# A change to a kernel

A Trainium2 kernel in raw Bass. Each change is traced through the code before it is run; then its result is given, and at the end why.

## The inputs

From the reference program:

~~~python
D_MODEL = 2048
BATCH = 1
SEQ = 256
DEPTH = 1
CHUNK = 64
N_META = 16
LEFT_PAD = CHUNK - N_META
Q_BLOCK = 128
MLA_HEADS = 16
Q_LORA = 512
KV_LORA = 512
QK_NOPE = 128
QK_ROPE = 64
V_HEAD = 128
MLA_WIDTH = MLA_HEADS * V_HEAD
MLA_SCALE = (QK_NOPE + QK_ROPE) ** -0.5
RET_HEADS = 8
RET_DK = 256
RET_DV = 256
RET_WIDTH = RET_HEADS * RET_DV
ROPE_BASE = 10000.0
IN_SIZES = (Q_LORA, KV_LORA, QK_ROPE, RET_HEADS * RET_DK, RET_HEADS * RET_DK, RET_WIDTH, RET_WIDTH, D_MODEL, D_MODEL)
IN_WIDTH = sum(IN_SIZES)
N_GROUPS = 4
EXPERTS_PER_GROUP = 8
N_EXPERTS = N_GROUPS * EXPERTS_PER_GROUP
TOP_K = 2
D_FF_EXPERT = 512
MOE_BLOCK = 128
ALPHA = (2.0 * DEPTH) ** 0.25
BETA = (8.0 * DEPTH) ** -0.25
LN_EPS = 1e-5
kernel_name = 'hybrid_mla_retention_hmoe_deepnorm'
_drawn_inputs = setup_inputs
def setup_inputs(seed: int = 0) -> dict:
    key = jax.random.key(seed)
    ks = jax.random.split(key, 24)
    f32 = jnp.float32
    def nrm(k, shape, scale):
        return jax.random.normal(k, shape, f32) * scale
    return {
        'x': nrm(ks[0], (BATCH, SEQ, D_MODEL), 1.0),
        'meta': nrm(ks[1], (N_META, D_MODEL), 1.0),
        'ln_in_g': 1.0 + nrm(ks[2], (D_MODEL,), 0.02),
        'ln_in_b': nrm(ks[3], (D_MODEL,), 0.02),
        'w_in': nrm(ks[4], (DEPTH, D_MODEL, IN_WIDTH), D_MODEL ** -0.5),
        'w_uq': nrm(ks[5], (DEPTH, Q_LORA, MLA_HEADS * (QK_NOPE + QK_ROPE)), Q_LORA ** -0.5),
        'w_ukv': nrm(ks[6], (DEPTH, KV_LORA, MLA_HEADS * (QK_NOPE + V_HEAD)), KV_LORA ** -0.5),
        'cq_g': 1.0 + nrm(ks[7], (DEPTH, Q_LORA), 0.02),
        'ckv_g': 1.0 + nrm(ks[8], (DEPTH, KV_LORA), 0.02),
        'ret_gn_g': 1.0 + nrm(ks[9], (DEPTH, RET_WIDTH), 0.02),
        'w_pa': nrm(ks[10], (DEPTH, MLA_WIDTH, D_MODEL), BETA * MLA_WIDTH ** -0.5),
        'w_pb': nrm(ks[11], (DEPTH, RET_WIDTH, D_MODEL), BETA * RET_WIDTH ** -0.5),
        'w_out': nrm(ks[12], (DEPTH, D_MODEL, D_MODEL), BETA * D_MODEL ** -0.5),
        'ln1_g': 1.0 + nrm(ks[13], (DEPTH, D_MODEL), 0.02),
        'ln1_b': nrm(ks[14], (DEPTH, D_MODEL), 0.02),
        'w_group': nrm(ks[15], (DEPTH, D_MODEL, N_GROUPS), D_MODEL ** -0.5),
        'b_group': nrm(ks[16], (DEPTH, N_GROUPS), 0.01),
        'w_expert': nrm(ks[17], (DEPTH, D_MODEL, N_EXPERTS), D_MODEL ** -0.5),
        'b_expert': nrm(ks[18], (DEPTH, N_EXPERTS), 0.01),
        'w1': nrm(ks[19], (DEPTH, N_EXPERTS, D_MODEL, D_FF_EXPERT), D_MODEL ** -0.5),
        'w3': nrm(ks[20], (DEPTH, N_EXPERTS, D_MODEL, D_FF_EXPERT), D_MODEL ** -0.5),
        'w2': nrm(ks[21], (DEPTH, N_EXPERTS, D_FF_EXPERT, D_MODEL), BETA * D_FF_EXPERT ** -0.5),
        'ln2_g': 1.0 + nrm(ks[22], (DEPTH, D_MODEL), 0.02),
        'ln2_b': nrm(ks[23], (DEPTH, D_MODEL), 0.02),
    }
def setup_inputs(seed=0):
    import zlib
    import numpy as np
    out = dict(_drawn_inputs(seed))
    spreads = {}
    factors = {'w_uq': 2.671,
     'cq_g': 8.0,
     'ckv_g': 8.0,
     'ret_gn_g': 32.166,
     'b_expert': 16.603,
     'ln2_g': 22.495,
     'ln2_b': 22.981,
     'b_group': 40.806}
    for name, (base, spread) in spreads.items():
        noise = np.random.default_rng([zlib.crc32(name.encode()), seed]).standard_normal(out[name].shape)
        drawn = base * np.exp(spread * noise) if base else spread * noise
        out[name] = __import__('jax').numpy.asarray(drawn.astype(out[name].dtype))
    for name, factor in factors.items():
        out[name] = (out[name] * factor).astype(out[name].dtype)
    return out
~~~

## The kernel

This version passes the check below. Parts that the changes do not touch are left out, as marked.

~~~python
from contextlib import ExitStack
import concourse.bass as bass
from concourse import mybir
F32 = mybir.dt.float32
F32R = mybir.dt.float32r
I32 = mybir.dt.int32
U32 = mybir.dt.uint32
ALU = mybir.AluOpType
ACT = mybir.ActivationFunctionType
AXX = mybir.AxisListType.X
P = 128
D_MODEL = 2048
KD = D_MODEL // P
# ... lines 14 to 38 left out
U = 2048
# ... lines 40 to 42 left out
HELD = 4
# ... lines 44 to 54 left out
def need(eng, sem, value):
    if not isinstance(value, int) or value > 0:
# ... lines 57 to 69 left out
def moe_trunk(nc, ins, out):
# ... lines 71 to 73 left out
    def place(name, shape, at, dtype=F32):
        size = 4
        for s in shape[1:]:
            size *= s
        assert base + at + size <= end, (name, base + at + size, end)
        return nc.alloc_sbuf_tensor_at(name, shape, dtype, offset=base + at)
    def sem(name):
        return ctx.enter_context(nc.semaphore(name))
    with ctx:
# ... lines 83 to 89 left out
        xin = place("xin", [P, TT, D_MODEL], 133120)
        xme = place("xme", [N_META, D_MODEL], 149504)
        mrg = place("mrg", [P, TT, D_MODEL], 165888)
# ... lines 93 to 130 left out
        st = place("st", [P, 2, 3 * P], R0 + 6144)
# ... lines 132 to 161 left out
        xr = place("xr", [P, TT, D_MODEL], 98304)
        gr = place("gr", [P, 2, D_MODEL], 114688)
# ... lines 164 to 230 left out
        s_mth = sem("s_mth")
        s_mtl = sem("s_mtl")
        w_in, w_uq, w_ukv = ins["w_in"][0], ins["w_uq"][0], ins["w_ukv"][0]
        w_pa, w_pb, w_out = ins["w_pa"][0], ins["w_pb"][0], ins["w_out"][0]
        def rows(w, u, c0, width=512):
            return w[512 * u:512 * (u + 1), bass.ds(c0, width)].rearrange("(k p) n -> p k n", p=P)
        def unit_view(t, slot, width=512):
            return t[:, slot, 0:4 * width].rearrange("p (k n) -> p k n", k=4)
        CONSTS = [(lng[:, :], ins["ln_in_g"]), (lnb[:, :], ins["ln_in_b"]), (ones[:, :], ins["ones"])]
        LATE = [(cg[:, 0, :], ins["cq_g"]), (cg[:, 1, :], ins["ckv_g"]), (rot[:, :], ins["rot"]),
                (cos_a[:, :], ins["cos_a"]), (sin_a[:, :], ins["sin_a"]), (cos_b[:, :], ins["cos_b"]),
                (sin_b[:, :], ins["sin_b"]), (gng[:, :], ins["ret_gn_g"])]
# ... lines 243 to 249 stand in the diff
        RING_AT = (32768, 49152, 0, 16384, 114688, 163840)
        raw2 = [place(f"raw2_{i}", [P, 2, U], at) for i, at in enumerate(RING_AT)]
        wl2 = [place(f"wl2_{i}", [P, 2, U], at, F32R) for i, at in enumerate(RING_AT)]
        wh2 = place("wh2", [P, HELD, U], 65536, F32R)
        xs = place("xs", [P, TT, KD, P], 98304)
        xg = place("xg", [P, 2, KD, 2, 2 * SLOTS], 131072, F32R)
        yt = place("yt", [P, KD, SEQ], 115712)
        hx = place("hx", [P, KF, 2 * SLOTS], 180224, F32R)
        yall = place("yall", [P, D_MODEL], 196608)
        ln1g = place("ln1g", [P, D_MODEL], 191488)
        ln1b = place("ln1b", [P, D_MODEL], 183296)
        wr = place("wr", [P, KD, N_GROUPS + N_EXP], 199680)
        g1t = place("g1t", [P, KD], 201984)
        b1t = place("b1t", [P, KD], 202048)
        lgt = place("lgt", [N_GROUPS + N_EXP, SEQ], 199680)
        gwr = place("gwr", [P, KD, N_GROUPS + N_EXP], 202112)
        wsum = place("wsum", [P, 2, N_GROUPS + N_EXP], 204416)
        wsumb = place("wsumb", [P, 2, N_GROUPS + N_EXP], K0 + 3968)
        lraw = place("lraw", [P, TT, N_GROUPS + N_EXP], K0 + 4256)
        negmu = place("negmu", [P, TT], K0 + 4576)
        yrow = place("yrow", [P, TT, 2, D_MODEL], RING_AT[0])
        acc = yrow[:, :, 0, :]
# ... lines 272 to 278 stand in the diff
        M0 = 183296
        ab = place("ab", [P, 2, FF], M0)
        sg = place("sg", [P, 4 * SLOTS], M0 + 4096)
        hv = place("hv", [P, KF, SLOTS], M0 + 5120)
        zeros = place("zeros", [P, 4 * SLOTS], 182272)
        pg = place("pg", [P, TT, 2 * SLOTS], M0 + 5120 + 1024)
        pd = place("pd", [P, TT, 2, 2 * SLOTS], M0 + 7168)
        wdc = place("wdc", [P, TT, 2, 2], M0 + 9216)
        wd = place("wd", [P, TT, N_EXP, 2], M0 + 9248)
        rk_ = place("rk_", [P, TT, N_EXP + 2], M0 + 9760)
        wt = place("wt", [P, TT, N_EXP], M0 + 10048)
        asg = place("asg", [P, TT, N_EXP], M0 + 10304)
        lg = place("lg", [P, TT, N_GROUPS + N_EXP], M0 + 10560)
# ... lines 292 to 302 left out
        before = place("before", [P, P], K0 + 3072)
# ... lines 304 to 313 left out
        gscr = nc.dram_tensor("gscr", (2, D_MODEL), F32).ap()
        xscr = nc.dram_tensor("xscr", (SEQ, D_MODEL), F32).ap()
        yscr = nc.dram_tensor("yscr", (SCRATCH_ROWS, D_MODEL), F32).ap()
# ... lines 317 to 330 left out
        s_back = sem("s_back")
# ... lines 332 to 343 left out
        s_wh2 = sem("s_wh2")
        s_wl2 = sem("s_wl2")
# ... lines 346 to 370 left out
        s_cmb = sem("s_cmb")
        s_yy = sem("s_yy")
        s_y = [sem(f"s_y{i}") for i in range(2 * TT)]
        s_ln2 = sem("s_ln2")
        s_fin = sem("s_fin")
        s_next = sem("s_next")
        s_l2 = sem("s_l2")
        s_acc = sem("s_acc")
        s_ln2b = sem("s_ln2b")
        s_sum = sem("s_sum")
        s_mean = sem("s_mean")
        s_sq2 = sem("s_sq2")
        s_res = sem("s_res")
# ... lines 384 to 394 stand in the diff
            return slice(SLOTS * (1 - par), SLOTS * (2 - par))
        def whole(turn, x):
            return x % 24 in XR
        def unit_no(turn, x):
            return 24 * turn + x if isinstance(turn, int) else None
        def raw_of(turn, x):
            return raw2[x % RING2 // 2][:, x % 2, :]
        def wl_of(turn, x):
            return wl2[x % RING2 // 2][:, x % 2, :]
        def landed2(eng, turn, x):
            eng.wait_ge(s_raw2[x % RING2 // LOAD2], 16 * (24 // RING2 * turn + x // RING2 + 1))
        def done(eng, turn, x):
            eng.wait_ge(s_used2, 24 * turn + x + 1)
# ... lines 408 to 418 left out
        def sync_experts(sp):
            def load(turn, x, to, src):
                n = unit_no(turn, x)
                if n is None or n >= RING2:
                    done(sp, turn, x + LOAD2 - 1 - RING2)
# ... lines 424 to 445 left out
            def pair(turn, p, first=False, last=False):
# ... lines 447 to 450 left out
                if first and isinstance(turn, int):
# ... lines 452 to 456 left out
                if last:
                    done(sp, turn, -5)
                    sp.dma_start(xb0[:, :, :].rearrange("q k p -> q (k p)"), xscr[0:P, :]).then_inc(s_back, 16)
                if last:
# ... lines 461 to 465 left out
            def one_round(turn, rounds):
# ... lines 467 to 469 left out
                pair(turn + PAIRS - 1, PAIRS - 1, last=True)
                down(turn + PAIRS - 1, 20, N_EXP - 1)
                sp.wait_ge(s_all, rounds)
                for t in range(TT):
                    for r in range(2):
                        if isinstance(turn, int):
                            done(sp, turn + PAIRS - 1, 12 + 2 * t + r)
                        sp.dma_start(yrow[:, t, r, :],
                                     yscr[SEQ * r + P * t:SEQ * r + P * (t + 1), :]).then_inc(s_y[2 * t + r], 16)
                if isinstance(turn, int):
                    done(sp, turn + PAIRS - 1, 17)
# ... lines 481 to 487 left out
            sp.dma_start(ln2g[:, :], ins["ln2_g"].broadcast_to([P, D_MODEL])).then_inc(s_ln2, 16)
            sp.dma_start(ln2b[:, :], ins["ln2_b"].broadcast_to([P, D_MODEL])).then_inc(s_ln2b, 16)
            rows_out = out[0].rearrange("(t p) d -> p t d", p=P)
            for i in range(2 * TT):
                sp.wait_ge(s_fin, i + 1)
                t, c = i // 2, slice(D_MODEL // 2 * (i % 2), D_MODEL // 2 * (i % 2 + 1))
                sp.dma_start(rows_out[:, t, c], acc[:, t, c]).then_inc(s_res, 16)
            sp.wait_ge(s_res, 16 * 2 * TT)
        def stage_constants(pool):
            pool.wait_ge(s_m, 9)
            for dst, src in ((ln1g[:, :], ins["ln1_g"].broadcast_to([P, D_MODEL])),
                             (ln1b[:, :], ins["ln1_b"].broadcast_to([P, D_MODEL])),
# ... lines 500 to 511 left out
        def pool_experts(pool):
            def scatter(filled, par):
                pool.wait_ge(s_h1, TT)
                pool.wait_ge(s_ye[par], filled)
                pool.indirect_dma_start(yscr[:, :], bass.IndirectOffsetOnAxis(dest[0:SLOTS, par:par + 1], 0),
                                        yall[own_rows(par), :], None, bounds_check=SCRATCH_ROWS - 1,
                                        oob_is_err=False).then_inc(s_scat[par], 16)
            def rows(n, turned=None):
                pool.wait_ge(s_xst, 16 * TT)
                if isinstance(n, int):
                    pool.wait_ge(s_noc, n)
                    pool.wait_ge(s_gt, GQ)
                else:
                    pool.wait_ge(s_turned, turned)
                pool.indirect_dma_start(xrows[:, :, :].rearrange("q k p -> q (k p)"), None, xscr[:, :],
                                        bass.IndirectOffsetOnAxis(rowno[:, 0:1], 0), bounds_check=SEQ - 1,
# ... lines 528 to 535 stand in the diff
            def rows_there(rounds):
                for par in range(2):
                    pool.wait_ge(s_scat[par], 16 * PAIRS * rounds - 16)
                if not isinstance(rounds, int):
                    pool.wait_ge(s_used2, 24 * PAIRS * rounds - 4)
                nc.gpsimd.tensor_tensor(marks[:, 5:6], half[:, 0:1], half[:, 0:1], ALU.mult).then_inc(s_all, 1)
                for r in range(2):
                    pool.wait_ge(s_y[2 + r], 16 * rounds)
                pool.wait_ge(s_yy, TT * rounds - 1)
                nc.gpsimd.tensor_tensor(acc[:, 1, :], acc[:, 1, :], yrow[:, 1, 1, :], ALU.add).then_inc(s_yy, 1)
            pairs(1, PAIRS)
            pool.wait_ge(s_nx, 1)
            more = pool.value_load(nxi[0:1, 0:1], min_val=0, max_val=ROUNDS - 1)
            rows_there(1)
            with pool.If(more > 0):
                with pool.Fori(0, more) as r:
                    pairs(PAIRS * (r + 1), PAIRS * (r + 2))
# ... lines 553 to 564 stand in the diff
                elif q == GQ - 1:
                    act.wait_ge(s_turned, g)
                else:
                    act.wait_ge(s_gt, (GQ - 1) * g + q + 2)
                nc.scalar.activation(xg[:, par, 4 * q:4 * q + 4, :, 0:SLOTS],
                                     ps[:, bank or 7 - q % 2, :].rearrange("p (k a s) -> p k a s", k=4, a=2),
                                     ACT.Copy).then_inc(s_xg, 1)
            def copy_up(turn, x, j, v):
                done(act, turn, x)
                need(act, s_hm, j)
                nc.scalar.activation(ab[:, v, :].rearrange("q (c p) -> q c p", c=KF),
                                     ps[:, v, :].rearrange("q (p c) -> q c p", c=KF),
                                     ACT.Copy).then_inc((s_ac, s_bc)[v], 1)
# ... lines 578 to 580 left out
            def outputs(turn, x, j, par, before_):
                done(act, turn, x)
                need(act, s_scat[par], 16 * before_)
                r = own_rows(par)
                nc.scalar.activation(yall[r, :].rearrange("p (b c) -> p b c", b=4), ps[r, 2:6, :],
                                     ACT.Copy, scale=wsc[r, par:par + 1]).then_inc(s_yc, 1)
            def last_outputs(turn):
                for c in range(2):
                    b = LAST_BANK[2 * c]
                    if c == 0:
                        done(act, turn, 23)
                        need(act, s_scat[1], 16 * turn)
                    h = slice(D_MODEL // 2 * c, D_MODEL // 2 * (c + 1))
                    r = own_rows(1)
                    nc.scalar.activation(yall[r, h].rearrange("p (b c) -> p b c", b=2), ps[r, b:b + 2, :],
                                         ACT.Copy, scale=wsc[r, 1:2]).then_inc((s_yh, s_yc)[c], 1)
            def pair(turn, par, first=False, early=None, last=False, rounds=None):
                for x in body(first):
                    k = step(x, first)
                    if k == 11:
# ... lines 601 to 608 stand in the diff
                        early()
                    if k == 0 and not first:
                        sigmoid(2 * turn - 1)
                    if k == 3:
                        copy_up(turn, x, 2 * turn, 0)
                    if k == 7 and not first:
                        outputs(turn, x, 2 * turn - 1, 1, turn - 1)
                    if k == 12 and not early:
                        sigmoid(2 * turn)
                    if k == 15:
                        copy_up(turn, x, 2 * turn + 1, 0)
                    if k == (23 if last else 19):
                        outputs(turn, x, 2 * turn, 0, turn)
                    if k == 23 and last:
                        act.wait_ge(s_back, 16 * rounds)
                        nc.scalar.activation(xn0[:, :].rearrange("q (p k) -> q k p", k=KD), xb0[:, :, :],
                                             ACT.Copy).then_inc(s_own[0], 1)
                    if k == 20 and last:
                        sigmoid(2 * turn + 1)
                    if k == 10 and last:
                        act.wait_ge(s_st, rounds)
                        nc.scalar.activation(selt[:, :], ps[:, 7, 0:SEQ], ACT.Copy, scale=1.0 / ALPHA).then_inc(s_stc, 1)
                    if k == 1 and last:
                        nc.scalar.activation(xn1[:, :].rearrange("q (p k) -> q k p", k=KD), xs[:, 1, :, :],
                                             ACT.Copy).then_inc(s_own[1], 1)
                    for q in range(GQ):
                        if k == (G_FIRST if first else G_AT)[q] and not last:
                            gathered(turn + 1, 1 - par, q)
            def one_round(turn, rounds, early=None):
                if not early:
                    for q in range(GQ):
                        gathered(turn, 0, q)
                    for x in range(HELD):
                        hi(turn, x)
                pair(turn, 0, first=True, early=early)
# ... lines 644 to 648 left out
                pair(turn + PAIRS - 1, 1, last=True, rounds=rounds)
# ... lines 650 to 655 left out
            for x in range(3):
                hi(0, x)
            act.wait_ge(s_lgt, 1)
            nc.scalar.activation(lgt[:, :], ps[0:N_GROUPS + N_EXP, 0, 0:SEQ], ACT.Copy).then_inc(s_lgc, 1)
            for t in range(TT):
                act.wait_ge(s_h1, t + 1)
                nc.scalar.activation(xs[:, t, :, :], mrg[:, t, :].rearrange("q (p k) -> q k p", k=KD),
                                     ACT.Copy).then_inc(s_xs, 1)
            hi(0, 3)
            for q in range(GQ):
                gathered(0, 0, q, FIRST_BANK[q])
            one_round(0, 1, early=weights_exp)
# ... lines 668 to 677 left out
        def vector_experts(dve, own):
# ... lines 679 to 684 left out
            dve.wait_ge(s_yt, 4)
            for t in range(TT):
                s = nc.vector.scalar_tensor_tensor(mrg[:, t, :], mrg[:, t, :], negmu[:, t:t + 1], ln1g[:, :],
                                                   ALU.add, ALU.mult)
            own.after(s)
            dve.wait_ge(s_rstd, 2 * RET_PAIRS + 4)
            def stream(t):
                nc.vector.scalar_tensor_tensor(mrg[:, t, :], mrg[:, t, :], rstd[:, t:t + 1], ln1b[:, :], ALU.mult,
                                               ALU.add).then_inc(s_h1, 1)
            def gathered_rest(g, par, q, bank=None):
                dve.wait_ge(s_xg, GQ * g + q + 1)
                k = slice(4 * q, 4 * q + 4)
                nc.vector.tensor_tensor(xg[:, par, k, :, SLOTS:2 * SLOTS],
# ... lines 698 to 705 stand in the diff
            def b3(v, n):
                return v.unsqueeze(2).broadcast_to([P, TT, n])
            def first_max(values, n, oh, tmp, top):
                own.after(nc.vector.tensor_reduce(top, values, AXX, ALU.max))
                own.after(nc.vector.tensor_tensor(tmp, values, b3(top, n), ALU.is_ge))
                own.after(nc.vector.scalar_tensor_tensor(tmp, tmp, -64.0, order[:, 0:n].unsqueeze(1).broadcast_to([P, TT, n]),
                                                         ALU.mult, ALU.add))
                own.after(nc.vector.tensor_reduce(top, tmp, AXX, ALU.min))
                own.after(nc.vector.tensor_tensor(oh, tmp, b3(top, n), ALU.is_equal))
            G, E = N_GROUPS, N_EXP
            dve.wait_ge(s_lg, 1)
            for t in range(TT):
                s = nc.vector.scalar_tensor_tensor(lraw[:, t, :], wsumb[:, 0, :], negmu[:, t:t + 1],
# ... lines 719 to 744 left out
            def gather_matrix(g, col):
                if isinstance(g, int) and g == 1:
# ... lines 747 to 761 left out
            for q in range(GQ):
                lo(0, q)
# ... lines 764 to 828 left out
            def last_rest(turn, rounds):
                for c in range(2):
                    dve.wait_ge((s_yh, s_yc)[c], (rounds, 2 * turn + 2)[c])
                    b = LAST_BANK[2 * c]
                    y = yall[own_rows(1), D_MODEL // 2 * c:D_MODEL // 2 * (c + 1)].rearrange("p (b c) -> p b c", b=2)
# ... lines 834 to 842 left out
            def pair(turn, p, par, first=False, early=None, last=False):
                for x in body(first):
                    k = step(x, first)
                    if k == (11 if first else 5):
                        select(turn, p)
                    if k == 1 and first:
                        gather_matrix(turn + 1, 2 * p + 2)
                    if k == 8 and first:
                        row_numbers(turn + 1, 3)
                        gather_matrix(turn + 2, 2 * p + 4)
                    if k == 20 and last:
                        product(2 * turn + 1, 1, turn)
                        hidden_split(2 * turn + 1, hx2)
# ... lines 856 to 863 stand in the diff
                        hidden(2 * turn - 1, 1, turn - 1)
                    if k == 1 and not first and not last:
                        gather_matrix(turn + 2, 2 * p + 4)
                    for q in range(GQ):
                        if k == (G_FIRST if first else G_AT)[q] and not last:
                            gathered_rest(turn + 1, 1 - par, q)
                    if k == 7 and not first:
                        output_rest(2 * turn - 1, 1)
                    if k == 12 and not early:
                        if not last:
                            row_numbers(turn + 2, 7, 2 * turn + 1)
                        hidden(2 * turn, 0, turn)
                    if k == (23 if last else 19):
                        output_rest(2 * turn, 0)
            def one_round(turn, rounds, early=None):
                if not early:
                    for q in range(GQ):
                        gathered_rest(turn, 0, q)
                    for x in range(HELD):
                        lo(turn, x)
                pair(turn, 0, 0, first=True, early=early)
                if early:
# ... lines 886 to 890 left out
                pair(turn + PAIRS - 1, PAIRS - 1, 1, last=True)
                choices(rounds)
                last_rest(turn + PAIRS - 1, rounds)
                return more if early else None
            more = one_round(0, 1, early=(exponents, combine_weights))
# ... lines 896 to 906 left out
            def normal(t, c):
                h = slice(D_MODEL // 2 * c, D_MODEL // 2 * (c + 1))
# ... lines 909 to 918 left out
            for c in range(4):
                collect(1, c)
                s = nc.vector.bn_stats(bst[:, 1, c, :], acc[:, 1, 512 * c:512 * (c + 1)])
                if c == 1:
                    dve.wait_ge(s_sum, 1)
                    nc.vector.tensor_scalar_mul(negmu[:, 0:1], mv[:, 0, 0:1], -1.0 / D_MODEL).then_inc(s_mean, 1)
# ... lines 925 to 929 left out
            nc.vector.tensor_scalar(var[:, 0:1], mv[:, 0, 1:2], 1.0 / D_MODEL, EPS, ALU.mult, ALU.add).then_inc(s_var, 1)
# ... lines 931 to 943 left out
        def tensor_experts(pe, turn_stream, logits):
            for j in range(4):
                turn_stream(j)
            def keep_warm(count, bank=4):
                for _ in range(count):
                    nc.tensor.matmul(ps[:, bank, 0:P], ones[:, :], ident[:, :], start=True, stop=True, skip_group_check=True)
# ... lines 950 to 973 left out
            def number_rows(n, bank):
                pe.wait_ge(s_pg, n + 1)
                for t in range(TT):
                    m = nc.tensor.matmul(ps[:, bank, 2:3], pg[:, t, :], tokm[:, t:t + 1], start=t == 0, stop=t == 1,
                                         skip_group_check=True)
                m.then_inc(s_no, 1)
            def gather_blocks(q, bank):
                for b in range(4):
                    for t in range(TT):
                        m = nc.tensor.matmul(ps[:, bank, P * b:P * (b + 1)], xs[:, t, 4 * q + b, :], pg[:, t, :],
                                             start=t == 0, stop=t == 1, skip_group_check=True)
                m.then_inc(s_gt, 1)
            def unit(turn, x, pairs_, start, stop):
                raw = whole(turn, x)
                if raw:
                    landed2(pe, turn, x)
                else:
                    pe.wait_ge(s_wl2, split_units(turn, x) + 1)
                one = len({id(a[0]) for a in pairs_}) == 1
                for i, (o, s, c) in enumerate(pairs_):
                    st, sp_ = (start and (i == 0 or not one)), (stop and (i == 3 or not one))
                    if raw:
# ... lines 996 to 1002 stand in the diff
            def up(turn, x, u, v, par, a):
                o = ps[:, v, :]
                unit(turn, x, [(o, xg[:, par, 4 * u + k, a, :], 512 * k) for k in range(4)], u == 0, u == 3)
            def down(turn, x, c, banks=(2, 3, 4, 5), of=hx):
                unit(turn, x, [(ps[:, banks[nb], :], of[:, c, :], 512 * nb) for nb in range(4)], c == 0, c == 3)
            def mix(turn, j, a, *waits, number=False):
                pe.wait_ge(s_ac, j + 1)
                pe.wait_ge(s_bc, j + 1)
                pe.wait_ge(s_pd, turn + 1)
                for s, v in waits:
                    need(pe, s, v)
                for v in range(2):
                    for f in range(KF):
                        c = SLOTS * (4 * v + f)
                        nc.tensor.matmul(ps[:, 6, c:c + SLOTS], ab[:, v, P * f:P * (f + 1)], fold[:, :],
                                         start=True, stop=True, skip_group_check=True)
                if number:
                    number_rows(turn + 2, 7)
                for t in range(TT):
                    m = nc.tensor.matmul(ps[:, 7, 0:2], pd[:, t, a, :], wdc[:, t, a, :], start=t == 0, stop=t == 1,
                                         skip_group_check=True)
                m.then_inc(s_hm, 1)
            def pair(turn, par, first=False, early=False, last=False, rounds=None):
                for x in body(first):
                    k = step(x, first)
                    j = 2 * turn
                    if early and k < 4:
# ... lines 1030 to 1034 left out
                    if early and k == 8:
                        pe.wait_ge(s_mxr, 1)
                        nc.tensor.transpose(ps[0:1, 5, 0:P], rs[:, 18:19], ident[:, :]).then_inc(s_mxt, 1)
                    if k == 16 and early:
# ... lines 1039 to 1046 left out
                    if k == (20 if last else 16):
                        pe.wait_ge(s_hxl, j + 1)
                        need(pe, s_ye[1], turn)
                    if k == (16 if last else 20):
# ... lines 1051 to 1054 left out
                    elif k < 8 or (20 <= k if last else 16 <= k < 20):
# ... lines 1056 to 1062 left out
                    if early and k < 2:
# ... lines 1064 to 1069 left out
                    if k == (14 if early else 12):
                        mix(turn, j, 0, *([(s_hp, j), (s_stc, rounds)] if last else
                                          [(s_xgl, GQ * (turn + 1) + (0 if first else 2))]), number=not last)
                    if k == 20 and last:
                        mix(turn, j + 1, 1, (s_hp, j + 1))
                    if k == 8 and last:
# ... lines 1076 to 1082 left out
                    for q in range(GQ):
                        if k == (G_FIRST if first else G_AT)[q] and not last:
                            gather(turn + 1, q, (s_hp, j if q < 2 and not first else j + 1))
            def stream_back(t, c):
                own_tile = (xn0, xn1)[t]
                nc.tensor.matmul(ps[:, FINAL_BANK[t][c], :], ident[:, :], own_tile[:, 512 * c:512 * (c + 1)],
                                 start=True, stop=False, skip_group_check=True)
            def last_pair_back(t, c):
                nc.tensor.matmul(ps[:, FINAL_BANK[t][c], :], selt[:, P * t:P * (t + 1)], yall[:, 512 * c:512 * (c + 1)],
                                 start=False, stop=True, skip_group_check=True).then_inc(s_cmb, 1)
            def one_round(turn, rounds, early=False):
                if not early:
                    for q in range(GQ):
                        gather(turn, q)
                pair(turn, 0, first=True, early=early)
# ... lines 1098 to 1102 left out
                pair(turn + PAIRS - 1, 1, last=True, rounds=rounds)
                last = turn + PAIRS - 1
                pe.wait_ge(s_hxl, 2 * last + 2)
                pe.wait_ge(s_hp, 2 * last + 2)
                for c in range(KF):
                    down(last, 20 + c, c, LAST_BANK, hx2)
                pe.wait_ge(s_ye[0], last + 1)
# ... lines 1110 to 1115 left out
                pe.wait_ge(s_ye[1], last + 1)
# ... lines 1117 to 1127 left out
            one_round(0, 1, early=True)
# ... lines 1129 to 1140 left out
        def _(sp):
            def load(n, turn, dst, src):
                need(sp, s_wused, n - RING1 + 1 + 4 * turn if n >= RING1 or not isinstance(turn, int) or turn else 0)
                sp.dma_start(dst, src).then_inc(s_raw[n % RING1], 16)
            def job(n, turn, w, c0):
                for u in range(4):
                    load(n + u, turn, unit_view(raw1, (n + u) % RING1), rows(w, u, c0))
# ... lines 1148 to 1150 left out
            for c in range(2):
                sp.dma_start(unit_view(raw1, 0)[:, 2 * c:2 * c + 2, :],
                             rows(w_in, 0, C_CKV)[:, 2 * c:2 * c + 2, :]).then_inc((s_first, s_raw[0])[c], 16)
            for u in range(1, 4):
                load(N_CKV + u, 0, unit_view(raw1, u), rows(w_in, u, C_CKV))
# ... lines 1156 to 1163 left out
            for g in range(MLA_PAIRS):
                load(N_KV + g, 0, unit_view(raw1, (N_KV + g) % RING1), rows(w_ukv, 0, 512 * g))
            for g in range(MLA_PAIRS):
# ... lines 1167 to 1169 left out
                src = rows(w_uq, 0, 384 * g, 384)
# ... lines 1171 to 1199 left out
        def _(act):
            def hi(n, turn=0):
                landed = 16 * (n // RING1 + 1 + turn + more_loads(n))
                act.wait_ge(s_raw[n % RING1], landed)
                need(act, s_wused, n - RING1 + 1 + 4 * turn if n >= RING1 else 0)
                c = 4 * unit_width(n)
                nc.scalar.activation(wh[:, n % RING1, 0:c], raw1[:, n % RING1, 0:c], ACT.Copy).then_inc(s_wh, 1)
# ... lines 1207 to 1211 left out
            def latents(j, last):
                act.wait_ge(s_wused, last + 1)
                b = LAT_BANK[j]
                c = LAT_C0[j]
                nc.scalar.activation(clat[:, j, :, c:LT], ps[:, b:b + 4, c:LT], ACT.Copy)
# ... lines 1217 to 1221 left out
            def latent_hi(j, count):
                act.wait_ge(s_cn, KR * count)
                c = LAT_C0[j]
                nc.scalar.activation((cqh, ckh)[j][:, :, c:LT], csq[:, j, :, c:LT], ACT.Copy).then_inc(s_ch, 1)
            def key_copy(g):
                act.wait_ge(s_wused, N_KV + g + 1)
                b = 4 * (g % 2)
                nc.scalar.activation(kn[:, 2 * g:2 * g + 2, :], ps[:, b:b + 2, 0:LT], ACT.Copy).then_inc(s_kc, 1)
            def query_copy(g):
                act.wait_ge(s_wused, N_Q + g + 1)
                b = 2 * (g % 4)
                nc.scalar.activation(qro[:, 2 * g + 1, :], ps[:, b + 1, 0:SEQ], ACT.Copy).then_inc(s_qc, 1)
                nc.scalar.activation(qn[:, 2 * g:2 * g + 2, :], ps[:, b, :].rearrange("p (a q) -> p a q", a=2),
                                     ACT.Copy).then_inc(s_qc, 1)
# ... lines 1236 to 1243 left out
            def transposed(h):
                act.wait_ge(s_pt, h + 1)
                need(act, s_pv, h - 1)
                nc.scalar.activation(pt[:, h % 2, :], ps[:, 4 + h % 2, 0:3 * P], ACT.Copy)
                nc.scalar.activation(ptm[0:2 * N_META, h % 2, :], ps[0:2 * N_META, 6 + h % 2, SEQ:2 * SEQ],
                                     ACT.Copy).then_inc(s_ptc, 1)
# ... lines 1250 to 1260 left out
            nc.scalar.activation(grow[:, :], ps[0:2 * KD, 7, 0:P], ACT.Copy).then_inc(s_gc0, 1)
            for c in range(2):
# ... lines 1263 to 1265 left out
                nc.scalar.activation(wh[:, 0, U // 2 * c:U // 2 * (c + 1)], raw1[:, 0, U // 2 * c:U // 2 * (c + 1)],
                                     ACT.Copy).then_inc((s_wh0, s_wh)[c], 1)
# ... lines 1268 to 1270 left out
            hi(1)
            affine(4)
            affine(5)
            hi(2)
            affine(6)
            affine(7)
            for n in range(N_GA):
# ... lines 1278 to 1283 left out
                if n == N_KV:
                    act.wait_ge(s_wused, N_KR + 1)
                    nc.scalar.activation(krt[:, :], ps[:, 4, 0:LT], ACT.Copy).then_inc(s_krc, 1)
# ... lines 1287 to 1291 left out
                if n:
                    hi(n + 2)
# ... lines 1294 to 1300 left out
            for i in range(H_MLA + 2):
                if i == 0:
                    query_copy(MLA_PAIRS - 1)
                hi(N_GA + i + 2)
# ... lines 1305 to 1310 left out
            for n in range(N_PA + 2, N_RET):
                hi(n + 2)
            act.wait_ge(s_zero, 1)
            def values(g, x):
                act.wait_ge(s_task, 10 * g + x + 1)
                if x < 2:
                    nc.scalar.activation(vn[:, x, :], ps[:, 6 + x, :], ACT.Copy).then_inc(s_vn, 1)
                else:
                    nc.scalar.activation(vnm[0:N_META, :], ps[0:N_META, 6, :], ACT.Copy).then_inc(s_vn, 1)
# ... lines 1320 to 1322 left out
            def retention(turn, first=False):
                for k in range(16):
                    hi(N_RET + k + 2, 4 * turn)
                    if k == 12:
                        act.wait_ge(s_wused, N_RET + 12 + 16 * turn)
                        act.wait_ge(s_rqr, turn + 1)
                        nc.scalar.activation(vt[:, :, :], ps[:, 2:6, 0:LT], ACT.Copy).then_inc(s_vt, 1)
# ... lines 1330 to 1333 left out
            def gates(turn, first=False):
                for k in range(8):
# ... lines 1336 to 1338 left out
                    hi(N_GB + k + 2, 2 * turn)
# ... lines 1340 to 1349 left out
            for b in range(KD):
                act.wait_ge(s_mt, b + 1)
                nc.scalar.activation(oth[:, b, :], ps[:, b % 8, 0:SEQ], ACT.Copy).then_inc(s_mth, 1)
            def turned(j):
                act.wait_ge(s_yt, j + 1)
                act.wait_ge(s_rd, 4)
                nc.scalar.activation(yt[:, 4 * j:4 * j + 4, :],
                                     ps[:, 2 * j:2 * j + 2, :].rearrange("p b (k q) -> p (b k) q", k=2),
                                     ACT.Copy).then_inc(s_ytc, 1)
            for k in range(14):
                hi(N_OUT + k + 2)
# ... lines 1361 to 1364 left out
        def _(dve):
            own = Chain(dve, s_dve)
            def lo(n, turn=0):
                dve.wait_ge(s_wh, n + 1 + 4 * turn)
                c = 4 * unit_width(n)
                nc.vector.tensor_tensor(wl[:, n % RING1, 0:c], raw1[:, n % RING1, 0:c],
                                        wh[:, n % RING1, 0:c].bitcast(F32), ALU.subtract).then_inc(s_wl, 1)
# ... lines 1372 to 1388 left out
            for c in range(2):
                h = slice(D_MODEL // 2 * c, D_MODEL // 2 * (c + 1))
# ... lines 1391 to 1406 left out
            for b in range(2, 8):
                split_input(b)
                if b == 4:
                    lo(1)
# ... lines 1411 to 1483 left out
            for n in range(N_GA):
# ... lines 1485 to 1493 left out
                lo(n + 2)
# ... lines 1495 to 1516 left out
            for i in range(H_MLA + 3):
# ... lines 1518 to 1521 left out
                if i < H_MLA + 2:
                    lo(N_GA + i + 2)
# ... lines 1524 to 1528 left out
            for n in range(N_PA + 2, N_RET):
                lo(n + 2)
# ... lines 1531 to 1538 left out
            def gates(turn, first=False):
                for k in range(8):
                    lo(N_GB + k + 2, 2 * turn)
# ... lines 1542 to 1546 left out
            def rope(dst, banks, width, c0, done):
# ... lines 1548 to 1556 left out
                nc.vector.tensor_tensor(dst[:, :, 1, :], dst[:, :, 1, :], tb, ALU.add).then_inc(done, 1)
            def scores(g, x):
                dve.wait_ge(s_task, 10 * g + 4 + x)
                if x < 2:
                    d = decay[:, bass.ds(2 * g + x, 1), :].squeeze(1)
                    b = 7 - x
                    nc.vector.tensor_tensor(st[:, x, 0:2 * P], ps[:, b, 0:2 * P], d, ALU.mult)
                    nc.vector.tensor_tensor(st[:, x, 2 * P:3 * P], ps[:, b, 2 * P:3 * P], d[:, 0:P],
# ... lines 1565 to 1615 left out
            def retention(turn, first=False):
                for k in range(16):
                    lo(N_RET + k + 2, 4 * turn)
# ... lines 1619 to 1678 left out
            for k in range(14):
                lo(N_OUT + k + 2)
# ... lines 1681 to 1721 left out
        def _(pe):
            def t_unit(n, turn, u, banks, c0=0, width=LT, ready=None, turned=None):
# ... lines 1724 to 1727 left out
                for k in range(4):
# ... lines 1729 to 1732 left out
                    for b, (bank, col, opens) in enumerate(banks):
                        c = 512 * k + P * b
                        for j, (w, s) in enumerate(((wh, hth), (wh, htl), (wl, hth))):
                            m = nc.tensor.matmul(ps[:, bank, col:col + width], w[:, n % RING1, c:c + P],
                                                 s[:, 4 * u + k, c0:c0 + width],
                                                 start=opens and u == 0 and k == 0 and j == 0,
                                                 stop=u == 3 and k == 3 and j == 2, skip_group_check=True)
# ... lines 1740 to 1743 left out
            def n_unit(n, turn, u, bank, srcs, c0, between=None):
                sh, sl = srcs
                need(pe, s_wl, n + 1 + 4 * turn)
                for k in range(4):
                    if k and between:
                        between(4 * u + k - 1)
                    for t in range(TT):
                        c = c0 + P * t
                        for j, (s, w) in enumerate(((sh, wh), (sh, wl), (sl, wh))):
                            m = nc.tensor.matmul(ps[:, bank + t, :], s[:, 4 * u + k, c:c + P],
                                                 w[:, n % RING1, 512 * k:512 * (k + 1)],
                                                 start=u == 0 and k == 0 and j == 0,
                                                 stop=u == 3 and k == 3 and j == 2, skip_group_check=True)
# ... lines 1757 to 1774 left out
            for _ in range(20):
                nc.tensor.matmul(ps[:, 6, 0:P], ident[:, :], ident[:, :], start=True, stop=True, skip_group_check=True)
# ... lines 1777 to 1784 left out
            for _ in range(8):
                nc.tensor.matmul(ps[:, 6, 0:P], ident[:, :], ident[:, :], start=True, stop=True, skip_group_check=True)
# ... lines 1787 to 1816 left out
            def values(g):
# ... lines 1818 to 1822 left out
                for col, c, opens in ((0, X0, True), (2 * VH, X1, False)):
                    for k in range(4):
                        for j, (s, w) in enumerate(((ckh, w4[0]), (ckh, w4[1]), (ckl, w4[0]))):
                            nc.tensor.matmul(ps[:, bank, col:col + 2 * VH], s[:, k, c:c + P],
                                             w[:, k, :, NOPE:NOPE + VH],
                                             start=opens and k == 0 and j == 0, stop=k == 3 and j == 2,
                                             skip_group_check=True)
                if g == 0:
                    pe.wait_ge(s_ckm, 1)
                for k in range(4):
                    for j, w in enumerate(w4):
                        m = nc.tensor.matmul(ps[0:2 * N_META, bank + 1, 0:2 * VH], ckm[:, k, :],
                                             w[:, k, :, NOPE:NOPE + VH], start=k == 0 and j == 0,
                                             stop=k == 3 and j == 1, skip_group_check=True)
                m.then_inc(s_wused, 1)
            def queries(g):
# ... lines 1839 to 1846 left out
                for b, col, opens, part in ((0, 0, True, 0), (0, SEQ, False, 2), (1, 0, True, 1)):
                    for k in range(4):
                        c = 384 * k + P * part
                        for j, (w, s) in enumerate(((wh, cqh), (wh, cql), (wl, cqh))):
                            m = nc.tensor.matmul(ps[:, bank + b, col:col + SEQ], w[:, n % RING1, c:c + P], s[:, k, X0:LT],
                                                 start=opens and k == 0 and j == 0, stop=k == 3 and j == 2,
                                                 skip_group_check=True)
                m.then_inc(s_wused, 1)
            def rotate(g):
                pe.wait_ge(s_qc, 2 * g + 1)
                nc.tensor.matmul(ps[:, 2 * (g % 4) + 1, SEQ:2 * SEQ], rot[:, :], qro[:, 2 * g + 1, :], start=True,
                                 stop=True, skip_group_check=True).then_inc(s_rotd, 1)
            def attend(h):
# ... lines 1860 to 1863 left out
                for t, (c0, kt) in enumerate(((0, KT0), (KT0, KT1))):
                    q = slice(P * t, P * (t + 1))
                    o = ps[:, 4 + h % 2, c0:c0 + kt]
                    nc.tensor.matmul(o, qn[:, h, q], kn[:, h, 0:kt], start=True, stop=False, skip_group_check=True)
                    m = nc.tensor.matmul(o, qro[:, 2 * g, q], kr[:, a, 0:kt], start=False, stop=True, skip_group_check=True)
# ... lines 1869 to 1881 left out
            def weigh(h):
# ... lines 1883 to 1886 left out
                nc.tensor.matmul(o, vx[:, 0, v], pt[:, h % 2, 0:SEQ], start=True, stop=False, skip_group_check=True)
                nc.tensor.matmul(o, vm[:, v], ptm[:, h % 2, :], start=False, stop=False, skip_group_check=True)
                nc.tensor.matmul(o[:, P:SEQ], vx[:, 1, v], pt[:, h % 2, SEQ:3 * P], start=False, stop=True,
                                 skip_group_check=True).then_inc(s_pv, 1)
# ... lines 1891 to 1957 left out
            def ret_scores(g, a):
# ... lines 1959 to 1964 left out
                for c0, w, q0, key in ((0, SEQ, 0, X0), (SEQ, P, P, X1)):
                    for d in range(2):
                        m = nc.tensor.matmul(ps[:, 7 - a, c0:c0 + w], rk[:, a, d, key:key + P], rq[:, a, d, q0:SEQ],
                                             start=d == 0, stop=d == 1, skip_group_check=True)
                m.then_inc(s_task, 1)
            def ret_meta_scores(g):
                pe.wait_ge(s_std, 3 * g + 1)
                for a in range(2):
                    for d in range(2):
                        m = nc.tensor.matmul(ps[0:N_META, 7, SEQ * a:SEQ * (a + 1)], rk[:, a, d, 0:X0],
                                             rq[:, a, d, :], start=d == 0, stop=d == 1, skip_group_check=True)
                m.then_inc(s_task, 1)
            def retain(g, a):
                pe.wait_ge(s_std, 3 * g + 3)
                v = slice(DK * a, DK * (a + 1))
                for t in range(TT):
                    o = ps[:, 6 + a, DK * t:DK * (t + 1)]
                    nc.tensor.matmul(o, stm[:, a, P * t:P * (t + 1)], vnm[:, v], start=True, stop=False,
                                     skip_group_check=True)
                    m = nc.tensor.matmul(o, st[:, a, P * t:P * (t + 1)], vn[:, 0, v], start=False, stop=t == 0,
                                         skip_group_check=True)
                m = nc.tensor.matmul(o, st[:, a, 2 * P:3 * P], vn[:, 1, v], start=False, stop=True,
                                     skip_group_check=True)
# ... lines 1988 to 2047 left out
            def logits(j):
                pe.wait_ge(s_ytc, j + 1)
                for b in range(4 * j, 4 * j + 4):
                    m = nc.tensor.matmul(ps[0:N_GROUPS + N_EXP, 0, 0:SEQ], gwr[:, b, :], yt[:, b, :],
                                         start=b == 0, stop=b == KD - 1, skip_group_check=True)
                if j == 3:
                    m.then_inc(s_lgt, 1)
            for j in range(4):
# ... lines 2056 to 2058 left out
                for u in range(4):
                    n = N_OUT + 4 * j + u
                    pe.wait_ge(s_wl, n + 1)
                    for k in range(4):
                        for t in range(TT):
                            for s, w in ((oth, wh), (oth, wl), (otl, wh)):
                                m = nc.tensor.matmul(ps[:, bank + t, :], s[:, 4 * u + k, P * t:P * (t + 1)],
                                                     w[:, n % RING1, 512 * k:512 * (k + 1)],
                                                     start=u == 0 and k == 0 and s is oth and w is wh,
                                                     stop=u == 3 and k == 3, skip_group_check=True)
# ... lines 2069 to 2116 left out
def kernel(**inputs):
# ... lines 2118 to 2131 left out
    out = nc.dram_tensor("out_0_dram", (1, SEQ, D_MODEL), F32, kind="ExternalOutput").ap()
# ... lines 2133 to 2135 left out
~~~

## The check

Each version is built for the chip and then run in the instruction-level simulator with its race detector on. The run must end, and the outputs must be finite and agree with the reference within bounds. A version can fail by a data race, a semaphore race, a deadlock, NaN or inf, wrong values, a read of memory that it has not written, or a refusal by the build. The simulator fills memory that was never written with NaN and refuses most reads of bytes that still belong to an earlier tile.

## Change 1, to the kernel above

~~~diff
--- before.py
+++ after.py
@@ -243,7 +243,6 @@
         N_CONST, N_LATE = len(CONSTS), len(LATE)
         XR = (4, 10, 16, 22)
         X_SPLIT = [sum(y not in XR for y in range(x)) for x in range(25)]
-        SPLITS = [x for x in range(24) if x not in XR]
         PAIRS = N_EXP // 2
         SCRATCH_ROWS = 2 * SEQ
         OUTSIDE = 4 * SCRATCH_ROWS
@@ -272,7 +271,7 @@
         selt = place("selt", [P, SEQ], 182272)
         xn1 = place("xn1", [P, D_MODEL], 131072)
         xb0 = place("xb0", [P, KD, P], 139264)
-        xn0 = place("xn0", [P, D_MODEL], 65536)
+        xn0 = place("xn0", [P, D_MODEL], 81920)
         xrows = place("xrows", [P, KD, P], 98304)
         ln2g = place("ln2g", [P, D_MODEL], RING_AT[2])
         ln2b = place("ln2b", [P, D_MODEL], RING_AT[2] + 8192)
@@ -384,11 +383,6 @@
         w1, w3, w2 = ins["w1"][0], ins["w3"][0], ins["w2"][0]
         def split_units(turn, x):
             return (24 - len(XR)) * (turn + x // 24) + X_SPLIT[x % 24]
-        def shifted(x, by):
-            n = len(SPLITS) * (x // 24) + X_SPLIT[x % 24] + by
-            return 24 * (n // len(SPLITS)) + SPLITS[n % len(SPLITS)]
-        def held(x):
-            return wh2[:, X_SPLIT[x % 24] % HELD, :]
         def own_rows(par):
             return slice(SLOTS * par, SLOTS * (par + 1))
         def other_rows(par):
@@ -528,8 +522,8 @@
                                         oob_is_err=False).then_inc(s_rows, 16)
             def pairs(first, end):
                 with pool.Fori(first, end) as p:
+                    rows(p + 1, p)
                     scatter(p, 0)
-                    rows(p + 1, p)
                     scatter(p, 1)
             pool.wait_ge(s_zs, 16 * (SCRATCH_ROWS // P))
             rows(1)
@@ -553,12 +547,14 @@
                     rows_there(r + 2)
         def scalar_experts(act):
             def hi(turn, x):
+                if whole(turn, x):
+                    return
                 landed2(act, turn, x)
-                if isinstance(turn, int) and split_units(turn, x) < HELD:
+                if isinstance(turn, int) and 24 * turn + x <= HELD:
                     act.wait_ge(s_wused, N_UNITS)
                 else:
-                    done(act, turn, shifted(x, -HELD))
-                nc.scalar.activation(held(x), raw_of(turn, x), ACT.Copy).then_inc(s_wh2, 1)
+                    done(act, turn, x - HELD)
+                nc.scalar.activation(wh2[:, x % HELD, :], raw_of(turn, x), ACT.Copy).then_inc(s_wh2, 1)
             def gathered(g, par, q, bank=None):
                 if isinstance(g, int) and g == 0:
                     act.wait_ge(s_gt, q + 1)
@@ -601,8 +597,8 @@
                         copy_up(turn, x, 2 * turn, 1)
                     if k == (19 if last else 23):
                         copy_up(turn, x, 2 * turn + 1, 1)
-                    if not whole(turn, x) and not (last and x == 19):
-                        hi(turn, shifted(x, HELD))
+                    if x + HELD != HELD or not early:
+                        hi(turn, x + HELD)
                     if k == 14 and early:
                         sigmoid(2 * turn)
                     if k == 9 and early:
@@ -698,8 +694,10 @@
                                         ps[:, bank or 7 - q % 2, :].rearrange("p (k a s) -> p k a s", k=4, a=2),
                                         xg[:, par, k, :, 0:SLOTS].bitcast(F32), ALU.subtract).then_inc(s_xgl, 1)
             def lo(turn, x):
+                if whole(turn, x):
+                    return
                 dve.wait_ge(s_wh2, split_units(turn, x) + 1)
-                nc.vector.tensor_tensor(wl_of(turn, x), raw_of(turn, x), held(x).bitcast(F32),
+                nc.vector.tensor_tensor(wl_of(turn, x), raw_of(turn, x), wh2[:, x % HELD, :].bitcast(F32),
                                         ALU.subtract).then_inc(s_wl2, 1)
             for t in range(TT):
                 stream(t)
@@ -856,8 +854,7 @@
                     if k == 13 and early:
                         row_numbers(turn + 2, 7, 2 * turn + 1)
                         hidden(2 * turn, 0, turn)
-                    if not whole(turn, x) and not (last and x == 19):
-                        lo(turn, shifted(x, HELD))
+                    lo(turn, x + HELD)
                     if k in (3, 10) and early:
                         early[k == 10]()
                     if k == 0 and not first:
@@ -996,7 +993,7 @@
                         m = nc.tensor.matmul(o, s.bitcast(F32), raw_of(turn, x)[:, c:c + 512], start=st, stop=sp_,
                                              skip_group_check=True)
                     else:
-                        nc.tensor.matmul(o, s, held(x)[:, c:c + 512], start=st, stop=False, skip_group_check=True)
+                        nc.tensor.matmul(o, s, wh2[:, x % HELD, c:c + 512], start=st, stop=False, skip_group_check=True)
                         m = nc.tensor.matmul(o, s, wl_of(turn, x)[:, c:c + 512], start=False, stop=sp_,
                                              skip_group_check=True)
                 m.then_inc(s_used2, 1)
~~~

### Trace

1. The diff, in order.
 - Constants: `SPLITS` goes.
 - `xn0` moves from 65536 to 81920, both inside `wh2`.
 - `shifted` and `held` go; they chose the `wh2` slot by a count of split units.
 - Pool `pairs`: `rows(p + 1, p)` moves ahead of `scatter(p, 0)`; touches `xrows`, `rowno`, `s_rows`, `s_turned`, `s_ye`, `s_scat`.
 - Scalar `hi`: returns on whole units, slot `x % HELD`, wait `done(act, turn, x - HELD)`.
 - Scalar `pair`: calls `hi(turn, x + HELD)`.
 - Vector `lo` and its call: the same numbering.
 - PE `unit`: reads `wh2[:, x % HELD, :]`.

2. Unit numbering. `body` and `step` are in lines left out. The printed uses fix their likely form: the last pair finishes with `down(last, 20 + c, ...)`, the removed test was `last and x == 19`, and `outputs` for the previous turn waits `done` at k = 7. This reads as x = 0..19 in a first pair (k = x, then x + 4 from x = 4) and x = -4..19 otherwise (k = x + 4). The later steps rest on this reading.

3. Does every split unit get exactly one `hi` and one `lo`? A first pair calls x + 4 = 4..23, and 0..3 come beforehand. Another pair calls 0..23. Whole units 4, 10, 16, 22 return, leaving 20 increments of `s_wh2` per turn, in unit order. `split_units(turn, x) + 1` counts the same 20: x = 5 gives 5, and x = 23 gives 20. At x = 19 of the last pair the call is for 23, which is now needed there; the old scheme had fetched it at x = 18. The early test skips only unit 4, which is whole. Counts agree.

4. Do the three engines name the same slot? The period 24 is a multiple of 4, and Python gives -4 % 4 = 0 = 20 % 4. A unit written by `hi` as turn t, x = 20 and read by PE as turn t + 1, x = -4 has slot 0 both ways. They agree.

5. May `hi` overwrite a slot still being read?
 - First trip: `hi(0, 5)` writes slot 1, waiting `s_used2 >= 2`, that is unit 1, its former user.
 - After a whole unit: `hi(0, 8)` writes slot 0 and waits for unit 4, raw. The last split user is unit 0, and PE matmuls complete in order, so unit 0 is done too. Its `lo` read is closed because PE waited `s_wl2` before unit 0.
 - Late: `hi(t, 20)` waits for 16; slot 0 was last used by 12.
 - Units 0..3 at integer turn 0 wait `s_wused` at `N_UNITS`, as before. The `<= HELD` bound also admits 4, which has already returned.

6. `wl2` shares its bytes with `raw2`. `lo` still subtracts in place into slot x % 12 after `s_wh2`, which covers the `hi` read of raw. The refill waits on `done`. Lookahead is now four units rather than up to five, so loads are needed no earlier. No overwrite appears.

7. Can the new waits at whole x close a cycle? At x = 10 early (k = 14), scalar runs `hi(14)`, waiting for unit 10, before `sigmoid(2 * turn)`. Vector sits at k = 13 in `row_numbers` and `hidden` before `lo(13)`. PE unit 10 reads raw and needs no `lo`; units up to 9 and also 11, 12 had theirs by x = 8. The `mix` at k = 14 waits `s_ac`, `s_bc`, `s_pd`, `s_xgl` and, in `number_rows`, `s_pg`, from copies at k = 3 and 11 and earlier vector work. So PE finishes unit 10 and the mix, and scalar and vector follow.

8. At x = 16 of the last pair (k = 20), `hi(20)` waits for unit 16 before `sigmoid(2 * turn + 1)`, and vector waits in `product` before `lo(20)`. Unit 16 needs `s_hxl >= j + 1`, from `hidden` at k = 12. Units 17..19 have `lo` from x = 13..15. The second `mix` needs the copy at k = 19. Unit 20 is reached only after `s_hxl >= 2 * last + 2`. At x = 4 and -2, unit x likewise is raw and precedes what scalar does afterwards. No cycle.

9. `xn0` at 81920 is 65536 + 2 * 8192: slot 2, 8192 bytes, exactly one slot. It is written at k = 23, x = 19, after `outputs` waited `done(act, turn, 19)`. Remaining units 20, 21, 23 use slots 0, 1, 3; 22 is whole. Slot 2's last user, unit 18, is done. The old address, slot 0, would now hold unit 20, so the move is consistent. `yrow` ends at 65536 and `xrows` starts at 98304, so neither overlaps.

10. Does a second round overwrite `xn0` before `stream_back` reads it? Scalar first runs `gathered` four times, waiting on PE gathers that PE issues after its previous round. TensorE matmuls complete in program order (the Trainium skill, "TensorE: Matmul & The Clock Gate"), so even a read at the round's end is finished.

11. Pool order. `rows(p + 1, p)` with register p waits only `s_xst` and `s_turned >= p`, then reads `rowno`. Formerly `scatter(p, 0)` ahead of it waited `s_ye[0] >= p`, and `output_rest` at k = 19 of turn p - 1 follows `row_numbers(p + 1)` at k = 12. Is `rowno` still ordered? `gather(p, 3)` runs in turn p - 1 with `(s_hp, j + 1)`, j = 2(p - 1). The product in `hidden(2 * turn, 0, turn)` is issued after `row_numbers(turn + 2, ...)` on vector, at k = 12 and at the early k = 13. Vector is a strict FIFO by that page. Hence `s_turned >= p` comes through `s_hp` after `rowno` for p + 1. The increment of `s_hp` itself is in lines left out; its name and thresholds fit.

12. At a second round's start, p = 16, `rowno` for 17 comes from `row_numbers(turn + 1, 3)` in turn 16. The displaced `s_ye[0] >= 16` is a turn-15 event and never ordered that write. Whether it is ordered is independent of the swap.

13. `xrows` reuse: `s_turned >= p` means group p's transposes have read it; unchanged. Delay of scatters: `outputs` at turn t needs `s_scat[0] >= 16 * t`. `scatter(t, 0)` is behind `rows(t + 1, t)`, whose wait is met in turn t - 1, or at the start of turn 16 in a second round, before k = 19. No hang; for p = 15, `gather(15, 3)` belongs to turn 14.

14. Weighing: slot numbering, counts and the `xn0` move fit each other. The riskiest new access is the earlier pool read of `rowno`, in the first round closed by `gather`'s `(s_hp, j + 1)` wait ahead of `s_turned`. Residual doubt lies in unprinted bodies. The forecast is a pass.

Verdict before the run: it passes the check (chance of passing: 84 in 100).

### Result

The version passed the check. It also gave the right result on a Trainium2 chip.

## Why change 1 passed

A near version failed with a data race:

~~~text
RaceCondition: Single-core race (core 0)
WRITE(xn0_156) without proper synchronization with prior op READ(wh2_135) which is DVE instruction #1468, but this WRITE is only synchronized with DVE instructions through #1461.
Prior Instruction I-5407 : DVE TensorTensor wait:S[s_wh2]>=318 out=[dt.float32r@wl2_4_133_set:[[4096, 128], [1, 2048]]] in=[dt.float32@raw2_4_127_set:[[4096, 128], [1, 2048]], dt.float32@wh2_135_set:[[8192, 128], [1, 2048]]] op=AluOpType.subtract  update:S[s_wl2]++1
[cut]
~~~

From that version to this one:

~~~diff
--- before.py
+++ after.py
@@ -272,5 +272,5 @@
         xn1 = place("xn1", [P, D_MODEL], 131072)
         xb0 = place("xb0", [P, KD, P], 139264)
-        xn0 = place("xn0", [P, D_MODEL], 65536)
+        xn0 = place("xn0", [P, D_MODEL], 81920)
         xrows = place("xrows", [P, KD, P], 98304)
         ln2g = place("ln2g", [P, D_MODEL], RING_AT[2])
~~~

The change numbers held slots by `wh2[:, x % HELD, :]`, so unit 20 now sits in slot 0, bytes 65536 to 73727. In the last pair, scalar issues `hi(turn, 20)` at x = 16 and writes `xn0` at x = 19, while unit 20 is still to be multiplied. The address of `xn0` is therefore where it could break.

The near version kept 65536. Its message names a DVE subtract with `wait:S[s_wh2]>=318` on `wl2_4`. `split_units(15, 20) + 1` is 20 * 15 + 17 + 1 = 318, and 20 % 12 // 2 is 4, so the reader is `lo` of unit 20. The printed waits before the `xn0` write cover unit 19 and `s_back`, not that `lo`. PE also reads the slot later in `down(last, 20 + c, ...)`; likely wrong weights there, not run.

`place("xn0", [P, D_MODEL], 81920)` is 65536 + 2 * 8192, exactly slot 2. Its last split user is unit 18, and unit 22 is whole and never held. `done(act, turn, x)` at x = 19 proves unit 18 multiplied, and PE had waited on `s_wl2` for its `lo`. The code's slot map and waits decide the case.

The trace in hindsight. The forecast was right. Step 9 decided it: it listed units 20, 21 and 23 in slots 0, 1 and 3, and said the old address "would now hold unit 20", which is the near version's race. Step 2 inferred `body` and `step`; steps 3, 7, 8 and 9 rest on it, and the message's count of 318 supports the slot of unit 20. Step 11 leaned on an unprinted increment of `s_hp`; the pass settles that doubt for the rounds the simulator ran. Step 12 left the order of `rowno` in a second round open; no printed result shows that round being run.

To carry over. When the slot formula of a ring changes, recompute for every tile placed over the ring which units are still pending at its write. Then check that the writer's wait covers both the subtract and the matmul of that slot's last unit.
